# A change to a kernel

A Trainium2 kernel in raw Bass. Each change is traced through the code before it is run; then its result is given, and at the end why.

## The inputs

From the reference program:

~~~python
D_MODEL = 1024
BATCH = 1
SEQ = 1024
DEPTH = 1
DEC_BATCH = 8
DEC_SEQ = 4
PAST_LEN = 2048
PAGE_SIZE = 128
N_HEADS = 8
HEAD_DIM = 64
ATT_WIDTH = N_HEADS * HEAD_DIM
CONV_GROUPS = 8
CONV_GROUP_CH = 64
CONV_CH = CONV_GROUPS * CONV_GROUP_CH
CONV_WIDTH = 3
D_FF = 4 * D_MODEL
Q_BLOCK = 128
EPS = 1e-6
N_MOD = 6
SB_SCALE = 1.0 / math.sqrt(HEAD_DIM)
SB_BIAS_INIT = -8.0
IN_SPLITS = (ATT_WIDTH,) * 3 + (CONV_CH,) * 3 + (D_MODEL,) * 2
IN_WIDTH = sum(IN_SPLITS)
IN_OFFSETS = np.cumsum(IN_SPLITS)[:-1].tolist()
kernel_name = "stickbreak_shortconv_gated_hybrid_step"
_drawn_inputs = setup_inputs
def setup_inputs(seed: int = 0) -> dict:
    key = jax.random.key(seed)
    ks = jax.random.split(key, 24)
    n_pages = PAST_LEN // PAGE_SIZE
    n_used = DEC_BATCH * n_pages
    n_phys = n_used + max(1, n_used // 4)
    f32 = jnp.float32
    nrm = lambda k, s, scale: jax.random.normal(k, s, f32) * scale
    page_table = jax.random.permutation(ks[7], n_phys)[:n_used].reshape(DEC_BATCH, n_pages).astype(jnp.int32)
    return {
        "x_prompt": nrm(ks[0], (BATCH, SEQ, D_MODEL), 1.0),
        "x_sample": nrm(ks[1], (DEC_BATCH, DEC_SEQ, D_MODEL), 1.0),
        "c_prompt": nrm(ks[2], (BATCH, D_MODEL), 1.0),
        "c_sample": nrm(ks[3], (DEC_BATCH, D_MODEL), 1.0),
        "cache_k": nrm(ks[4], (DEPTH, n_phys, PAGE_SIZE, N_HEADS, HEAD_DIM), 1.0),
        "cache_v": nrm(ks[5], (DEPTH, n_phys, PAGE_SIZE, N_HEADS, HEAD_DIM), 1.0),
        "state_conv": nrm(ks[6], (DEPTH, DEC_BATCH, CONV_WIDTH - 1, CONV_CH), 1.0),
        "page_table": page_table,
        "rms_g1": 1.0 + nrm(ks[8], (DEPTH, D_MODEL), 0.02),
        "rms_g2": 1.0 + nrm(ks[9], (DEPTH, D_MODEL), 0.02),
        "w_ada": nrm(ks[10], (DEPTH, D_MODEL, N_MOD * D_MODEL), 0.2 * D_MODEL ** -0.5),
        "b_ada": nrm(ks[11], (DEPTH, N_MOD * D_MODEL), 0.01),
        "w_in": nrm(ks[12], (DEPTH, D_MODEL, IN_WIDTH), D_MODEL ** -0.5),
        "q_norm_g": 1.0 + nrm(ks[13], (DEPTH, HEAD_DIM), 0.02),
        "k_norm_g": 1.0 + nrm(ks[14], (DEPTH, HEAD_DIM), 0.02),
        "sb_bias": SB_BIAS_INIT + nrm(ks[22], (DEPTH, N_HEADS), 0.1),
        "conv_w": nrm(ks[15], (DEPTH, CONV_WIDTH, CONV_CH), CONV_WIDTH ** -0.5),
        "conv_b": nrm(ks[16], (DEPTH, CONV_CH), 0.01),
        "w_att_out": nrm(ks[17], (DEPTH, ATT_WIDTH, D_MODEL), ATT_WIDTH ** -0.5),
        "w_conv_out": nrm(ks[18], (DEPTH, CONV_CH, D_MODEL), CONV_CH ** -0.5),
        "w_o": nrm(ks[19], (DEPTH, D_MODEL, D_MODEL), D_MODEL ** -0.5),
        "w_mlp1": nrm(ks[20], (DEPTH, D_MODEL, D_FF), D_MODEL ** -0.5),
        "w_mlp2": nrm(ks[21], (DEPTH, D_FF, D_MODEL), D_FF ** -0.5),
    }
def setup_inputs(seed=0):
    import zlib
    import numpy as np
    out = dict(_drawn_inputs(seed))
    spreads = {}
    factors = {'cache_k': 8.0,
     'cache_v': 8.0,
     'rms_g2': 8.0,
     'b_ada': 2.856,
     'q_norm_g': 8.0,
     'k_norm_g': 2.93,
     'sb_bias': 8.0,
     'conv_b': 64.0,
     'w_att_out': 8.0,
     'state_conv': 5.905}
    for name, (base, spread) in spreads.items():
        noise = np.random.default_rng([zlib.crc32(name.encode()), seed]).standard_normal(out[name].shape)
        drawn = base * np.exp(spread * noise) if base else spread * noise
        out[name] = __import__('jax').numpy.asarray(drawn.astype(out[name].dtype))
    for name, factor in factors.items():
        out[name] = (out[name] * factor).astype(out[name].dtype)
    return out
~~~

## The kernel

This version passes the check below. Parts that the changes do not touch are left out, as marked.

~~~python
from contextlib import ExitStack
from collections import namedtuple
import numpy as np
import concourse.bass as bass
from concourse import mybir
F32 = mybir.dt.float32
F32R = mybir.dt.float32r
I32 = mybir.dt.int32
ALU = mybir.AluOpType
ACT = mybir.ActivationFunctionType
ds = bass.ds
P = 128
D = 1024
SEQ = 1024
DEC_B = 8
DEC_T = 4
NS = DEC_B * DEC_T
T = SEQ + NS
NCH = 3
CH = T // NCH
LASTP = SEQ - 2 * CH
HD = 64
# ... lines 23 to 25 left out
CONV = 512
CB = CONV // P
FF = 4096
DB = D // P
PAGES = 16
# ... lines 31 to 35 left out
GRP = 4
SCALE = 1.0 / float(np.sqrt(HD))
SMALL = {}
_at = 0
for _n, _w in (("cT", 72), ("b_ada", 48), ("g1", 8), ("g2", 8), ("conv_w", 12), ("conv_b", 4), ("gq", 1), ("gk", 1),
               ("bias8", 8), ("biasrow", 1), ("hist", 64)):
    SMALL[_n] = (_at, _at + _w)
    _at += _w
N_SMALL = _at
# ... lines 45 to 57 stand in the diff
        out += [("m1", f), ("m2", f - 1)]
    return out + [("m2", FFG - 1)]
class Plan:
    def __init__(self):
        self.where = []
# ... lines 63 to 66 left out
        for cb in range(CB):
# ... lines 68 to 70 left out
        self.merge0 = len(self.where)
        self.where += [W_MERGE + b for b in range(DB)]
        self.wo0 = len(self.where)
        self.where += [W_WO + b for b in range(DB)]
        self.mlp0 = len(self.where)
        self.m1_unit, self.m2_unit = {}, {}
        for kind, f in mlp_order():
# ... lines 78 to 86 left out
    def add(self, kind, u, c, eng, banks):
        n = len(self.groups)
        bank = banks[(n - self.base) % len(banks)]
        self.groups.append(Group(kind, u, c, bank, eng, self.counts[eng] + 1, self.held.get(bank)))
        self.counts[eng] += 1
        self.held[bank] = (eng, self.counts[eng])
        for x in u if isinstance(u, tuple) else (u,):
            self.end[x] = n + 1
# ... lines 95 to 97 left out
    def build(self):
# ... lines 99 to 110 left out
        for i in range(16):
            for c in range(NCH):
# ... lines 113 to 129 stand in the diff
                if f == 0:
                    order = [(q, c) for c in range(NCH) for q in (0, 1)] + [(q, c) for q in (2, 3) for c in range(NCH)]
# ... lines 132 to 135 left out
            else:
                for q in range(4):
                    for m in (0, 1):
                        for c in range(NCH):
                            self.add("m2", self.m2_unit[f, q], (f, q, m, c), "d", b5)
# ... lines 141 to 146 stand in the diff
STEPS = []
for _p in range(NPAIR):
    for _i in range(8):
        for _c in range((8 - _i + 3) // 4):
            _n = min(512, SEQ - P * _i - 512 * _c)
            STEPS.append(Step(_p, _i, _c, _n, P * _i + 512 * _c + _n == SEQ))
NSTEP = len(STEPS)
ITEMS = [(g, j) for g in (0, 1) for j in range(-1, PAGES)]
# ... lines 155 to 161 stand in the diff
    for k in range(TICKS):
# ... lines 163 to 171 left out
        if k in ITEM_AT and m > 1:
            TURN_AT[k] = m - 2
        elif m == NITEM and m - 1 not in TURN_AT.values():
# ... lines 175 to 180 stand in the diff
ticks()
SLOTS = ("scores", "dense_a", "sturn", "sscore", "turn", "dense_b", "ada", "av", "sav")
# ... lines 183 to 197 left out
    late = [("dense", u) for u in range(40, len(PLAN.where))]
    return out + [(a, b) for _, a, b in sorted(middle)] + late
RAW = raw_order()
RAW_OF = {x: i for i, x in enumerate(RAW)}
NRAW = 3
ADA_ORDER = [m for kind, m in RAW if kind == "ada"]
ADA_NTH = {m: i for i, m in enumerate(ADA_ORDER)}
# ... lines 205 to 212 left out
KV = kv_order()
KV_OF = {x[:2]: i for i, x in enumerate(KV)}
NKV = 3
def load_order():
    first = RAW_OF["dense", 14]
    late = RAW_OF["dense", 40]
# ... lines 219 to 230 left out
def program(nc, a):
    ctx = ExitStack()
    with ctx:
        here = [1152]
        def put(name, shape, dt, at=None):
            size = int(np.prod(shape[1:])) * 4
            if at is None:
                at = here[0]
                here[0] += (size + 31) // 32 * 32
            assert at + size <= 229344, (name, at + size)
            return nc.alloc_sbuf_tensor_at(name, shape, dt, offset=at)
        small = put("small", [P, N_SMALL], F32)
# ... lines 243 to 249 stand in the diff
        zero = put("zero", [P, 1], F32)
        eps = put("eps", [P, 1], F32)
        raw = [put(f"raw{s}", [P, 1024], F32) for s in range(NRAW)]
        wh = [put(f"wh{s}", [P, 1024], F32R) for s in (0, 1)]
        wl = [put(f"wl{s}", [P, 1024], F32R) for s in (0, 1)]
        act8 = put("act8", [P, DB, T], F32)
# ... lines 256 to 258 left out
        W = here[0]
        top = [W]
        def inw(name, shape, dt, at=None):
            if at is None:
                at = top[0]
                top[0] += (int(np.prod(shape[1:])) * 4 + 31) // 32 * 32
            return put(name, shape, dt, at=at)
# ... lines 266 to 278 left out
        gt = [inw(f"gt{s}", [P, T], F32) for s in (0, 1)]
        up_at = top[0]
        up = inw("up", [P, SEQ + 2], F32)
        us = inw("us", [P, DEC_B, 6], F32)
# ... lines 283 to 290 left out
        qrs = [inw(f"qrs{s}", [P, CH], F32, at=at_at + 1408 * (2 + s)) for s in (0, 1)]
        oyH = inw("oyH", [P, DB, T], F32R, at=W)
# ... lines 293 to 298 stand in the diff
        sc = [inw(f"sc{s}", [P, CH], F32) for s in range(3)]
        sq = [inw(f"sq{s}", [P, CH], F32) for s in (0, 1)]
        rst2 = inw("rst2", [P, T], F32)
        hs2 = inw("hs2", [P, DB, NS], F32)
        smp = [inw(f"smp{s}", [P, NS], F32) for s in (0, 1)]
        mixH = put("mixH", [P, DB, T], F32R, at=hid0)
        mixL = put("mixL", [P, DB, T], F32R, at=hid0 + 4 * DB * T)
# ... lines 306 to 312 stand in the diff
            return small[:, b + lo:e if hi is None else b + hi]
        def tb(name, rows=P, lo=0, hi=None):
            b, e = TABLES[name]
            return tables[0:rows, b + lo:e if hi is None else b + hi]
        ident = tb("ident")
        gate_dram = nc.dram_tensor("gate_scratch", (16, P, T), F32).ap()
# ... lines 319 to 331 stand in the diff
            return slice(c * CH, (c + 1) * CH)
        samp = slice(SEQ, T)
        QK_N = 24
        V0 = PLAN.phase["v"][0]
        MERGE0, WO0, MLP0 = (PLAN.phase[n][0] for n in ("merge", "wo", "mlp"))
# ... lines 337 to 339 left out
        def _(sp):
# ... lines 341 to 385 left out
            def load_gates(b):
                if b < 4:
                    sp.wait_ge(S["split_lo"], 2 * NCH)
                else:
                    sp.wait_ge(S["mix_lo"], NCH * (b - 3))
# ... lines 391 to 397 stand in the diff
            for b in range(4):
# ... lines 399 to 418 left out
        def _(pool):
            steps = [0]
            def mark(inst):
                inst.then_inc(S["pool_step"], 1)
                steps[0] += 1
# ... lines 424 to 429 stand in the diff
                i = RAW_OF["dense", u]
                free = PLAN.free_at(u)
                if free:
                    pool.wait_ge(S["dense_done"], free)
                pool.wait_ge(S[f"raw_in{i % NRAW}"], 16 * (i // NRAW + 1))
                src = raw[i % NRAW]
                mark(pool.tensor_tensor(wh[u % 2][:, :], src[:, :], zero[:, 0:1].to_broadcast([P, 1024]), ALU.add))
                pool.wait_ge(S["pool_step"], steps[0])
                pool.tensor_tensor(wl[u % 2][:, :], src[:, :], wh[u % 2][:, :].bitcast(F32), ALU.subtract)\
                    .then_inc(S["split"], 1)
# ... lines 440 to 448 left out
                pool.tensor_tensor(wvL[:, :, n], src, wvH[:, :, n].bitcast(F32), ALU.subtract).then_inc(S["split"], 1)
# ... lines 450 to 468 left out
            ends = {PLAN.free_at(u): u for u in range(14, 42)}
            for k in range(TICKS):
# ... lines 471 to 474 left out
                if k in ITEM_AT:
# ... lines 476 to 482 stand in the diff
            pe.wait_ge(S["small_in"], 48)
            pe.wait_ge(S["consts"], 1)
# ... lines 485 to 488 left out
            def three(out, triples, halfway=None):
                n, end = 0, 3 * len(triples) - 1
                for xh, xl, yh, yl in triples:
                    for x, y in ((xh, yh), (xl, yh), (xh, yl)):
                        mm = pe.matmul(out, x, y, start=n == 0, stop=n == end)
# ... lines 494 to 500 left out
            def dense(g, src_h, src_l, kts=range(DB), halfway=None):
                u, c = GROUPS[g].u, GROUPS[g].c
                pe.wait_ge(S["split"], u + 1)
                release(g)
                three(bank[GROUPS[g].bank][:, 0:CH],
                      [(*wcols(u, kt), src_h[:, kt, chunk(c)], src_l[:, kt, chunk(c)]) for kt in kts], halfway)\
                    .then_inc(S["dense_done"], 1)
            def ada(m, out):
# ... lines 509 to 516 stand in the diff
                    mm = pe.matmul(bank[c][:, 0:CH], ones[:, :], sqx[b % 2][:, chunk(c)], start=b == 0, stop=b == DB - 1)
                mm.then_inc(S["rms_done"], 1)
            pe.wait_ge(S["c_ready"], 1)
            def first_units(kt):
                pe.wait_ge(S["h_lo"], kt + 1)
                pe.wait_ge(S["h_sample"], kt + 1)
                for g in range(6):
                    u, c = GROUPS[g].u, GROUPS[g].c
                    out = bank[GROUPS[g].bank][:, 0:CH]
                    x, xl = wcols(u, kt)
                    pe.matmul(out, x, hH[:, kt, chunk(c)], start=kt == 0, stop=False)
                    pe.matmul(out, xl, hH[:, kt, chunk(c)], start=False, stop=False)
                    mm = pe.matmul(out, x, hL[:, kt, chunk(c)], start=False, stop=kt == DB - 1)
                    if kt == DB - 1:
                        mm.then_inc(S["dense_done"], 1)
            pe.wait_ge(S["split"], 2)
            for kt in range(DB):
# ... lines 534 to 544 stand in the diff
                if g >= 2:
                    pe.wait_ge(S["qk_rs"], g - 1)
                if g < 2:
                    pe.wait_ge(S["mods_done"], 16)
# ... lines 549 to 566 left out
            def scores(k):
                st = STEPS[k]
                for h in (0, 1):
                    half = slice(HD * h, HD * h + HD)
                    if k:
                        pe.wait_ge(S["beta_done"], 2 * (k - 1) + h + 1)
# ... lines 573 to 579 stand in the diff
            def turn(k):
                st = STEPS[k]
                for h in (0, 1):
# ... lines 583 to 588 left out
                    for j in range(st.n // P):
                        mm = pe.transpose(bank[4 + h][:, j * P:(j + 1) * P], beta[x % 4][:, 1 + j * P:1 + (j + 1) * P], ident)
                    mm.then_inc(S["at_done"], 1)
            def values(k):
# ... lines 593 to 605 stand in the diff
                    pe.wait_ge(S["qb_ready"], 1)
                pe.wait_ge(S["beta_done"], min(2 * k + 1, 2 * NSTEP))
# ... lines 608 to 641 left out
            def gather(g):
# ... lines 643 to 645 left out
                for p in range(NPAIR):
                    mm = pe.matmul(g_ps[:, 16 * p:16 * p + 16], osel[:, p * P:(p + 1) * P], tb("selG"), start=True, stop=True)
                mm.then_inc(S["s_g"], 1)
            for k in range(TICKS):
                if k < NSTEP:
# ... lines 651 to 656 stand in the diff
                    sample_scores(ITEM_AT[k], k)
# ... lines 658 to 672 left out
            for g in range(MERGE0, WO0):
                c = GROUPS[g].c
                if g < MERGE0 + 2 * NCH:
                    pe.wait_ge(S["split_lo"], 2 * c + (1 if GROUPS[g].kind == "ya" else 2))
                dense(g, oyH, oyL, kts=range(4) if GROUPS[g].kind == "ya" else range(4, 8))
            def rms2(n):
                b, c = GROUPS[WO0 + n].u - PLAN.wo0, GROUPS[WO0 + n].c
# ... lines 680 to 700 stand in the diff
                        pe.wait_ge(S["hid_lo"], 12 * (f + 1))
                    u = GROUPS[g].u
                    pe.wait_ge(S["split"], u + 1)
# ... lines 704 to 708 left out
        def _(act):
            steps = [0]
            def mark(inst):
                inst.then_inc(S["act_step"], 1)
                steps[0] += 1
            def own():
# ... lines 715 to 723 stand in the diff
                    act.wait_ge(S["rms_done"], b - 1)
                act.activation(sqx[b % 2][:, :], xt[:, b, :], ACT.Square).then_inc(S["squares"], 1)
            act.wait_ge(S["rms_done"], DB)
# ... lines 727 to 770 left out
            def probability(k):
                st = STEPS[k]
                for h in (0, 1):
# ... lines 774 to 777 left out
                    act.activation(beta[x % 4][:, 1:st.n + 1], bank[2 + h][:, 0:st.n], ACT.Sigmoid,
                                   bias=sm("bias8", 2 * st.p + h, 2 * st.p + h + 1), scale=SCALE).then_inc(S["beta_done"], 1)
            def sample_probability(m):
                n = NS if ITEMS[m][1] < 0 else PAGE
                act.wait_ge(S["s_z"], m + 1)
                if m >= 2:
# ... lines 784 to 790 stand in the diff
                if kind == "hc":
                    act.wait_ge(S["dense_done"], g + 1)
                    act.activation(gt[0][:, chunk(c)], ps, ACT.Copy).then_inc(S["bank_act"], 1)
                elif kind == "gate":
                    n = u - 24
                    if c == 0 and n >= 2:
                        act.wait_ge(S[f"spill{n % 2}"], 16 * (n // 2 + (CB if n % 2 else 0)))
                    if c == 0 and n == 1:
                        act.wait_ge(S["spill1"], 16 * CB)
                    act.wait_ge(S["dense_done"], g + 1)
# ... lines 801 to 806 stand in the diff
                if what == "gate":
                    act.wait_ge(S["bank_act"], GROUPS[g].at)
                    act.dma_start(gate_dram[n], gt[n % 2][:, :]).then_inc(S[f"spill{n % 2}"], 16)
# ... lines 810 to 812 left out
            def split_hi(c):
                act.wait_ge(S["o_out"], 8 * NPAIR)
                act.wait_ge(S["s_o"], 2)
                act.activation(oyH[:, 0:NPAIR, chunk(c)], act8[:, 0:NPAIR, chunk(c)], ACT.Copy).then_inc(S["split_hi"], 1)
                act.wait_ge(S["yc_in"], 16 * CB)
                act.activation(oyH[:, NPAIR:DB, chunk(c)], act8[:, NPAIR:DB, chunk(c)], ACT.Copy).then_inc(S["split_hi"], 1)
            for k in range(TICKS):
                if k < NSTEP:
# ... lines 821 to 842 stand in the diff
                b, c = GROUPS[WO0 + n].u - PLAN.wo0, GROUPS[WO0 + n].c
                act.wait_ge(S["x1_done"], n + 1)
                if n >= 2:
# ... lines 846 to 872 stand in the diff
                    f, q, c = GROUPS[g].c
                    act.wait_ge(S["dense_done"], g + 1)
# ... lines 875 to 881 left out
        def _(dve):
            steps = [0]
            ts, tt, stt, cp = dve.tensor_scalar, dve.tensor_tensor, dve.scalar_tensor_tensor, dve.tensor_copy
            def mark(inst):
                inst.then_inc(S["dve_step"], 1)
                steps[0] += 1
            def own():
                dve.wait_ge(S["dve_step"], steps[0])
            def f(t):
                return t.bitcast(F32)
            def per_sequence(col):
                return mods[:, col, 1:9].unsqueeze(2).to_broadcast([P, DEC_B, DEC_T])
            def by_sequence(t):
# ... lines 895 to 906 stand in the diff
                    ts(mods[:, m, :], ps, x, gain, ALU.add, ALU.mult).then_inc(S["mods_done"], 1)
# ... lines 908 to 913 stand in the diff
                dve.wait_ge(S["mods_done"], 2 * b + 2)
                x, t = xt[:, b, 0:SEQ], hs[b % 2]
                stt(x, x, mods[:, DB + b, 0:1], rst[:, 0:SEQ], ALU.mult, ALU.mult).then_inc(S["scaled"], 1)
# ... lines 917 to 1023 left out
                    .then_inc(S["s_o"], 1)
            def convolve(cb):
# ... lines 1026 to 1048 stand in the diff
                cb = (u - 12) // 3
                if kind == "C":
                    dve.wait_ge(S["dense_done"], g + 1)
                    dve.wait_ge(S["bank_act"], GROUPS[g - NCH].at)
                    if c < NCH - 1:
                        tt(up[:, chunk(c)], ps, gt[0][:, chunk(c)], ALU.mult).then_inc(S["bank_dve"], 1)
                        return
                    mark(cp(us[:, :, 4:6], sm("hist", 16 * cb, 16 * cb + 16).rearrange("p (b j) -> p b j", j=2)))
# ... lines 1057 to 1065 stand in the diff
                    if c == NCH - 1:
                        dve.wait_ge(S["bank_dve"], GROUPS[g].at)
                        dve.sem_inc(S["yc_ready"], 1)
            def split_lo(c):
                for n, blocks in enumerate((slice(0, NPAIR), slice(NPAIR, DB))):
                    dve.wait_ge(S["split_hi"], 2 * c + n + 1)
                    tt(oyL[:, blocks, chunk(c)], act8[:, blocks, chunk(c)], f(oyH[:, blocks, chunk(c)]), ALU.subtract)\
                        .then_inc(S["split_lo"], 1)
# ... lines 1074 to 1091 stand in the diff
                    sample_out(TURN_AT[k] // (PAGES + 1))
                    sample_gathered(TURN_AT[k] // (PAGES + 1))
# ... lines 1094 to 1100 stand in the diff
                    g = MERGE0 + 2 * n + part
                    x = act8[:, 2 * (b % 4) + part, chunk(c)]
                    dve.wait_ge(S["dense_done"], g + 1)
                    tt(x, bank[GROUPS[g].bank][:, 0:CH], x, ALU.mult).then_inc(S["bank_dve"], 1)
                dve.wait_ge(S["bank_dve"], GROUPS[MERGE0 + 2 * n + 1].at)
# ... lines 1106 to 1112 stand in the diff
            for n in range(NCH * DB):
                merged(n)
# ... lines 1115 to 1117 left out
            def gated_add(g, col, b, c, before, done=None):
                ps = bank[GROUPS[g].bank]
# ... lines 1120 to 1136 left out
            def add_wo(n):
                g = WO0 + n
                b, c = GROUPS[g].u - PLAN.wo0, GROUPS[g].c
                dve.wait_ge(S[f"x_in{b}"], 32)
                gated_add(g, 16 + b, b, c, evictions("wo", "d"), S["x1_done"] if c == 2 else None)
# ... lines 1142 to 1154 stand in the diff
                    def sample_mods(m0):
                        return mods[:, m0:m0 + DB, 1:9].unsqueeze(3).to_broadcast([P, DB, DEC_B, DEC_T])
                    by_b = hs2[:, :, :].rearrange("p k (b t) -> p k b t", b=DEC_B)
                    mark(tt(hs2[:, :, :], act8[:, :, samp], rst2[:, samp].unsqueeze(1).to_broadcast([P, DB, NS]), ALU.mult))
                    own()
# ... lines 1160 to 1182 stand in the diff
                    fg, q, c = GROUPS[g].c
                    dve.wait_ge(S["bank_act"], GROUPS[g].at)
# ... lines 1185 to 1207 left out
def lay(x):
# ... lines 1209 to 1227 left out
    def table(name):
        b, e = TABLES[name]
        return tables[:, b:e]
# ... lines 1231 to 1235 left out
    for g in (0, 1):
        valid = (new[None, :] // 4 == GRP * g + r[:, None] // 32) & (new[None, :] % 4 > r[:, None] % 4)
# ... lines 1238 to 1243 stand in the diff
    weights = np.concatenate([columns(x["w_ada"][0]), columns(x["w_in"][0]), merge, columns(x["w_o"][0]),
# ... lines 1245 to 1258 left out
    tail = res["out_tail"].transpose(1, 0, 2).reshape(CONV, 18).T
# ... lines 1260 to 1278 left out
~~~

## The check

Each version is built for the chip and then run in the instruction-level simulator with its race detector on. The run must end, and the outputs must be finite and agree with the reference within bounds. A version can fail by a data race, a semaphore race, a deadlock, NaN or inf, wrong values, a read of memory that it has not written, or a refusal by the build. The simulator fills memory that was never written with NaN and refuses most reads of bytes that still belong to an earlier tile. The race detector takes semaphore waits and drains, with what follows from them, as order. Queue order serves between TensorE's matmuls and transposes, except in the row-tile case below; on another engine it does not order a compute instruction's write after an earlier compute instruction's read, whatever the distance. It also counts as data races, when nothing orders them, two engines on one PSUM bank and 32-partition quadrant, reads included; two matmuls from different row tiles of one tiling mode into one bank and quadrant; and two Pool instructions in which different Q7 cores both read or both write the same 16 partitions, the cores being counted from each operand's start partition. A wait on an engine's compute instruction covers its earlier compute instructions. Most reads of SBUF or PSUM bytes last written under another tensor's name are refused, padding included.

## Change 1, to the kernel above

~~~diff
--- before.py
+++ after.py
@@ -45,13 +45,19 @@
 TABLES = {}
 _at = 0
 for _n, _w in (("ident", 128), ("headones", 128), ("scanmask", 513), ("trikeys", 128), ("newkeep", 66), ("newvalid", 256),
-               ("selG", 16), ("headrow", 8)):
+               ("selG", 16), ("headrow", 8), ("sel9", 9)):
     TABLES[_n] = (_at, _at + _w)
     _at += _w
 N_TABLES = _at
 W_ADA, W_IN, W_MERGE, W_WO, W_M1, W_M2 = 0, 48, 88, 96, 104, 136
 N_UNITS = 168
 Group = namedtuple("Group", "kind u c bank eng at before")
+def by_chunks(blocks):
+    return [(b, c) for c in range(NCH) for b in blocks]
+def by_blocks(blocks):
+    return [(b, c) for b in blocks for c in range(NCH)]
+MERGE_ORDER = by_blocks(range(6)) + by_chunks((6, 7))
+WO_ORDER = by_chunks((0, 1)) + by_blocks(range(2, 6)) + by_chunks((6, 7))
 def mlp_order():
     out = [("m1", 0)]
     for f in range(1, FFG):
@@ -113,17 +119,12 @@
                 self.add("gate", 24 + i, c, "a", (0, 1))
         b5 = (0, 1, 2, 3, 4)
         self.start("merge")
-        for b in range(DB):
-            for c in range(NCH):
-                self.add("ya", self.merge0 + b, c, "d", b5)
-                self.add("yb", self.merge0 + b, c, "d", b5)
+        for b, c in MERGE_ORDER:
+            self.add("ya", self.merge0 + b, c, "d", b5)
+            self.add("yb", self.merge0 + b, c, "d", b5)
         self.start("wo")
-        for b in range(6):
-            for c in range(NCH):
-                self.add("wo", self.wo0 + b, c, "d", b5)
-        for c in range(NCH):
-            for b in (6, 7):
-                self.add("wo", self.wo0 + b, c, "d", b5)
+        for b, c in WO_ORDER:
+            self.add("wo", self.wo0 + b, c, "d", b5)
         self.start("mlp")
         for kind, f in mlp_order():
             if kind == "m1":
@@ -141,6 +142,11 @@
     def free_at(self, u):
         before = u - 6 if u in (12, 13) else u - 2
         return self.end[before] if before >= 0 else 0
+SC_NTH = {}
+for _c in range(NCH):
+    for _b in range(DB if _c == 1 else 5):
+        SC_NTH[_c, _b] = len(SC_NTH)
+SC_SLOT = {_x: _n % 3 for _x, _n in SC_NTH.items()}
 PLAN = Plan()
 GROUPS = PLAN.groups
 Step = namedtuple("Step", "p i c n final")
@@ -155,7 +161,7 @@
 NITEM = len(ITEMS)
 TICKS = 51
 MIX0 = PLAN.phase["mix"][0]
-DENSE_A, DENSE_B, ITEM_AT, TURN_AT, ADA_AT = {}, {}, {}, {}, {}
+DENSE_A, DENSE_B, ITEM_AT, TURN_AT, ADA_AT, ADA_TURN_AT = {}, {}, {}, {}, {}, {}
 def ticks():
     g, m, n = MIX0, 0, 16
     end = PLAN.phase["merge"][0]
@@ -175,6 +181,7 @@
             TURN_AT[k] = m - 1
         if k % 3 != 0 and n < 48:
             ADA_AT[k] = n
+            ADA_TURN_AT[k + 1] = n
             n += 1
     assert g == end and m == NITEM and n == 48, (g, end, m, n)
     assert sorted(TURN_AT.values()) == list(range(NITEM)), TURN_AT
@@ -243,7 +250,8 @@
         tables = put("tables", [P, N_TABLES], F32)
         ones = put("ones", [P, P], F32)
         mods = put("mods", [P, NMOD * DB, 9], F32)
-        cT = put("cT", [P, DB, 9], F32)
+        cT = put("cT", [P, DB, 32], F32)
+        ada_y = [put(f"ada_y{s}", [P, P], F32) for s in (0, 1)]
         b1 = put("b1", [P, 16], F32)
         tail = put("tail", [P, CB, 18], F32)
         pages = put("pages", [1, DEC_B * PAGES], I32)
@@ -293,6 +301,7 @@
         oyL = inw("oyL", [P, DB, T], F32R, at=W + 4 * DB * T)
         h2H = inw("h2H", [P, DB, T], F32R, at=W)
         h2L = inw("h2L", [P, DB, T], F32R, at=W + 4 * DB * T)
+        h2f = inw("h2f", [P, DB, T], F32, at=W + 4 * DB * T)
         top[0] = W + 8 * DB * T
         rel = [inw(f"rel{s}", [P, CH], F32) for s in (0, 1)]
         rsq = [inw(f"rsq{s}", [P, CH], F32) for s in (0, 1)]
@@ -306,7 +315,7 @@
         hidH = [put(f"hidH{s}", [P, 4, T], F32R, at=hid0 + 32 * T * s) for s in (0, 1)]
         hidL = [put(f"hidL{s}", [P, 4, T], F32R, at=hid0 + 32 * T * s + 16 * T) for s in (0, 1)]
         bank = [ctx.enter_context(nc.psum_tensor(f"bank{b}", [P, 512], F32)) for b in range(8)]
-        sz_ps, ada_ps, st_ps, o_ps = bank[2][:, 0:P], bank[3][:, 0:9], bank[4][:, 0:P], bank[6][:, 0:P]
+        sz_ps, ada_ps, st_ps, o_ps = bank[2][:, 0:P], bank[3][:, 0:P], bank[4][:, 0:P], bank[6][:, 0:P]
         O_ps, g_ps = bank[7], bank[7][:, 0:64]
         def sm(name, lo=0, hi=None):
             b, e = SMALL[name]
@@ -319,13 +328,13 @@
         yc_dram = nc.dram_tensor("yc_scratch", (CB, P, T), F32).ap()
         S = {n: ctx.enter_context(nc.semaphore(n)) for n in """
             small_in x_in0 x_in1 x_in2 x_in3 x_in4 x_in5 x_in6 x_in7 consts raw_in0 raw_in1 raw_in2 split pool_step wv_done
-            csig c_ready squares rms_done rstd dense_done bank_dve bank_act dve_step act_step
+            csig c_ready ada_copied ada_turned conv_first squares rms_done rstd dense_done bank_dve bank_act dve_step act_step
             ada_done mods_done scaled h_hi h_lo h_sample qk_sq qk_sum qk_rs qk_ready kout vout
             z_done beta_done scan_done a_done at_done at_out av_done o_out
             qb_ready s_z s_beta s_scan s_a s_t s_at s_av s_osel s_g s_o
             kv_in0 kv_in1 kv_in2 spill0 spill1 conv_ready yc_ready tail_ready tail_out
             yc_in split_hi split_lo gate_in0 gate_in1 gate_in2 gate_in3 t1_done mix_add mix_hi mix_lo
-            x1_done squares2 rms2_done rstd2 scaled2 h2_hi h2_lo hid_hi hid_lo y_ready y_out
+            x1_done squares2 rms2_done rstd2 scaled2 h2_hi h2_lo p_scaled p_hi p_lo hid_hi hid_lo y_ready y_out
         """.split()}
         block = ctx.enter_context(nc.Block())
         def chunk(c):
@@ -391,7 +400,7 @@
                 for part in (0, 1):
                     sp.dma_start(act8[:, 2 * (b % 4) + part, :], gate_dram[2 * b + part]).then_inc(S[f"gate_in{b % 4}"], 16)
             def load_x(b):
-                sp.wait_ge(S["mix_lo"], NCH * (5 + b // 2))
+                sp.wait_ge(S["mix_lo"], (15, 18, 24, 24)[b // 2])
                 sp.dma_start(act8[:, b, :], a["xT"][:, b, :]).then_inc(S[f"x_in{b}"], 16)
             sp.wait_ge(S["spill0"], 16 * 8)
             sp.wait_ge(S["spill1"], 16 * (CB + 8))
@@ -424,6 +433,7 @@
             mark(pool.memset(zero[:, :], 0.0))
             mark(pool.memset(eps[:, :], EPS))
             mark(pool.memset(ones[:, :], 1.0))
+            mark(pool.memset(cT[:, :, :], 0.0))
             pool.wait_ge(S["pool_step"], steps[0])
             pool.sem_inc(S["consts"], 1)
             def split(u):
@@ -476,7 +486,24 @@
                     sample_a(ITEM_AT[k])
                 if k in DENSE_B and DENSE_B[k] + 1 in ends:
                     split(ends[DENSE_B[k] + 1])
-            for u in range(42, len(PLAN.where)):
+            def second_scaled(c):
+                cols = slice(c * CH, c * CH + (CH if c < 2 else LASTP))
+                pool.wait_ge(S["rstd2"], c + 1)
+                pool.wait_ge(S["x1_done"], 20 + 2 * c)
+                for b in (5, 6, 7):
+                    pool.tensor_tensor(h2f[:, b, cols], act8[:, b, cols], rst2[:, cols], ALU.mult)\
+                        .then_inc(S["p_scaled"], 1)
+                for b in (5, 6, 7):
+                    pool.wait_ge(S["p_hi"], (3 if c else 0) + b - 4)
+                    pool.tensor_tensor(h2L[:, b, cols], h2f[:, b, cols], h2H[:, b, cols].bitcast(F32), ALU.subtract)\
+                        .then_inc(S["p_lo"], 1)
+            for u in range(42, PLAN.mlp0):
+                split(u)
+            second_scaled(0)
+            split(PLAN.mlp0)
+            split(PLAN.mlp0 + 1)
+            second_scaled(2)
+            for u in range(PLAN.mlp0 + 2, len(PLAN.where)):
                 split(u)
         @block.tensor
         def _(pe):
@@ -509,8 +536,14 @@
                 i = RAW_OF["ada", m]
                 pe.wait_ge(S[f"raw_in{i % NRAW}"], 16 * (i // NRAW + 1))
                 for kt in range(DB):
-                    mm = pe.matmul(out, raw[i % NRAW][:, kt * P:(kt + 1) * P], cT[:, kt, :], start=kt == 0, stop=kt == DB - 1)
+                    at = 32 * (kt % 4)
+                    mm = pe.matmul(out[at:at + 32, :], cT[:, kt, :], raw[i % NRAW][:, kt * P:(kt + 1) * P],
+                                   start=kt < 4, stop=kt >= 4, tile_position=(0, at))
                 mm.then_inc(S["ada_done"], 1)
+            def ada_turn(m, out):
+                n = ADA_NTH[m]
+                pe.wait_ge(S["ada_copied"], n + 1)
+                pe.matmul(out[:, 0:9], ada_y[n % 2][:, :], tb("sel9"), start=True, stop=True).then_inc(S["ada_turned"], 1)
             for b in range(DB):
                 pe.wait_ge(S["squares"], b + 1)
                 for c in range(NCH):
@@ -534,11 +567,13 @@
                 for m in (kt, DB + kt):
                     if kt:
                         pe.wait_ge(S["mods_done"], ADA_NTH[m] - 1)
-                    ada(m, bank[6 + m // DB][:, 0:9])
+                    ada(m, bank[6 + m // DB][:, 0:P])
                 if kt == 0:
                     pe.wait_ge(S["rstd"], NCH)
-                    continue
-                first_units(kt - 1)
+                else:
+                    first_units(kt - 1)
+                for m in (kt, DB + kt):
+                    ada_turn(m, bank[6 + m // DB])
             first_units(DB - 1)
             def head_sums(g):
                 pe.wait_ge(S["qk_sq"], g + 1)
@@ -573,7 +608,9 @@
                     if h == 0 and k - 1 in ITEM_AT:
                         pe.wait_ge(S["s_beta"], ITEM_AT[k - 1] + 1)
                     if h == 1 and k - 1 in ADA_AT:
-                        pe.wait_ge(S["mods_done"], ADA_NTH[ADA_AT[k - 1]] + 1)
+                        pe.wait_ge(S["ada_copied"], ADA_NTH[ADA_AT[k - 1]] + 1)
+                    if h == 1 and k - 1 in ADA_TURN_AT:
+                        pe.wait_ge(S["mods_done"], ADA_NTH[ADA_TURN_AT[k - 1]] + 1)
                     at = P * st.i + 512 * st.c
                     pe.matmul(bank[2 + h][:, 0:st.n], act8[half, st.p, P * st.i:P * st.i + P],
                               act8[half, NPAIR + st.p, at:at + st.n], start=True, stop=True).then_inc(S["z_done"], 1)
@@ -593,13 +630,14 @@
                 st = STEPS[k]
                 if st.c == 0 and k:
                     pe.wait_ge(S["o_out"], 8 * st.p + st.i)
-                for h in (0, 1):
-                    pe.wait_ge(S["at_out"], 2 * k + h + 1)
-                    head = slice((2 * st.p + h) * HD, (2 * st.p + h + 1) * HD)
-                    for j in range(st.n // P):
+                pe.wait_ge(S["at_out"], 2 * k + 2)
+                for j in range(st.n // P):
+                    for h in (0, 1):
+                        head = slice((2 * st.p + h) * HD, (2 * st.p + h + 1) * HD)
                         mm = pe.matmul(o_ps[HD * h:HD * h + HD, :], vsb[:, st.i + 4 * st.c + j, head], AT[h][:, j * P:(j + 1) * P],
                                        start=st.c == 0 and j == 0, stop=st.final and j == st.n // P - 1)
-                    mm.then_inc(S["av_done"], 1)
+                        if j == st.n // P - 1:
+                            mm.then_inc(S["av_done"], 1)
             def sample_scores(m, k):
                 g, j = ITEMS[m]
                 if m == 0:
@@ -651,6 +689,9 @@
                     scores(k)
                 if k in DENSE_A:
                     dense(DENSE_A[k], hH, hL)
+                if k in ADA_TURN_AT:
+                    pe.wait_ge(S["beta_done"], min(2 * k + 2, 2 * NSTEP))
+                    ada_turn(ADA_TURN_AT[k], ada_ps)
                 if k in TURN_AT:
                     sample_turn(TURN_AT[k], k)
                 if k in ITEM_AT:
@@ -680,21 +721,29 @@
                 pe.wait_ge(S["squares2"], n + 1)
                 pe.matmul(bank[5 + c][:, 0:CH], ones[:, :], sq[n % 2][:, :], start=b == 0, stop=b == DB - 1)\
                     .then_inc(S["rms2_done"], 1)
-            pe.wait_ge(S["mix_lo"], NCH * DB)
+            def sums_during(n):
+                for x in {20: (18, 19), 21: (), 22: (), 23: (20, 21)}.get(n, (n - 1,) if n else ()):
+                    rms2(x)
             pe.wait_ge(S["s_o"], 2)
             for n in range(QK_N):
-                dense(WO0 + n, mixH, mixL, halfway=(lambda n=n: rms2(n - 1)) if n else None)
+                if n < 6:
+                    pe.wait_ge(S["mix_lo"], 20 + 2 * WO_ORDER[n][1])
+                dense(WO0 + n, mixH, mixL, halfway=lambda n=n: sums_during(n))
+            def last_sums():
+                rms2(22)
+                rms2(23)
             for g in range(MLP0, len(GROUPS)):
                 if GROUPS[g].kind == "m1":
                     f, q, c = GROUPS[g].c
                     if f == 0:
-                        pe.wait_ge(S["h2_lo"], DB * (c + 1) + (c == NCH - 1))
+                        pe.wait_ge(S["h2_lo"], (5, 13, 19)[c])
+                        pe.wait_ge(S["p_lo"], (3, 3, 6)[c])
                     u = GROUPS[g].u
                     pe.wait_ge(S["split"], u + 1)
                     release(g)
                     three(bank[GROUPS[g].bank][:, 0:CH],
                           [(*wcols(u, kt), h2H[:, kt, chunk(c)], h2L[:, kt, chunk(c)]) for kt in range(DB)],
-                          (lambda: rms2(QK_N - 1)) if g == MLP0 else None).then_inc(S["dense_done"], 1)
+                          last_sums if g == MLP0 else None).then_inc(S["dense_done"], 1)
                 else:
                     f, q, m, c = GROUPS[g].c
                     if q == m == c == 0:
@@ -715,9 +764,9 @@
                 act.wait_ge(S["act_step"], steps[0])
             act.preload_act_table_set("sigmoid_and_others")
             act.wait_ge(S["small_in"], 48)
-            act.activation(cT[:, :, :].rearrange("p k c -> p (k c)"), sm("cT"), ACT.Sigmoid).then_inc(S["csig"], 1)
+            act.wait_ge(S["consts"], 1)
+            act.activation(cT[:, :, 0:9], sm("cT").rearrange("p (k c) -> p k c", k=DB), ACT.Sigmoid).then_inc(S["csig"], 1)
             act.preload_act_table_set("natural_log_exp_and_others")
-            act.wait_ge(S["consts"], 1)
             for b in range(DB):
                 act.wait_ge(S[f"x_in{b}"], 16)
                 if b >= 2:
@@ -784,7 +833,15 @@
                     act.wait_ge(S["s_t"], m - 1)
                 act.activation(sbeta[m % 2][:, 1:n + 1], sz_ps[:, 0:n], ACT.Sigmoid, bias=sm("biasrow"), scale=SCALE)\
                     .then_inc(S["s_beta"], 1)
-            spills = {}
+            spills, firsts = {}, {}
+            def convolve_first(cb, g):
+                w, bias = sm("conv_w", cb, cb + 1), sm("conv_b", cb, cb + 1)
+                if cb:
+                    act.wait_ge(S["spill1"], 16 * cb)
+                act.wait_ge(S["bank_dve"], GROUPS[g].at)
+                act.activation(gt[1][:, 0:SEQ], up[:, 2:SEQ + 2], ACT.Identity, scale=w, bias=bias).then_inc(S["conv_first"], 1)
+                act.activation(gt[1][:, samp].rearrange("p (b t) -> p b t", b=DEC_B), us[:, :, 2:6], ACT.Identity, scale=w, bias=bias)\
+                    .then_inc(S["conv_first"], 1)
             def evict(g, k):
                 kind, u, c = GROUPS[g].kind, GROUPS[g].u, GROUPS[g].c
                 ps = bank[GROUPS[g].bank][:, 0:CH]
@@ -801,6 +858,8 @@
                     act.activation(gt[n % 2][:, chunk(c)], ps, ACT.Sigmoid).then_inc(S["bank_act"], 1)
                     if c == NCH - 1:
                         spills[k + 1] = ("gate", n, g)
+                elif kind == "C" and c == NCH - 1:
+                    firsts[k if DENSE_A.get(k) == g else k + 1] = ((u - 12) // 3, g)
                 elif kind == "B" and c == NCH - 1:
                     spills[k + 1] = ("yc", (u - 12) // 3, g)
             def spill(what, n, g):
@@ -821,22 +880,24 @@
                     probability(k)
                 if k in spills:
                     spill(*spills[k])
+                if k in firsts:
+                    convolve_first(*firsts.pop(k))
+                if k > NSTEP:
+                    split_hi(k - NSTEP - 1)
                 if k in DENSE_A:
                     evict(DENSE_A[k], k)
                 if k in ITEM_AT:
                     sample_probability(ITEM_AT[k])
                 if k in DENSE_B:
                     evict(DENSE_B[k], k)
-                if k == NSTEP + 1:
-                    split_hi(0)
+                if k in firsts:
+                    convolve_first(*firsts.pop(k))
             spill(*spills[TICKS])
             act.wait_ge(S["tail_ready"], 1)
             act.dma_start(a["tail"], tail[:, :, :]).then_inc(S["tail_out"], 16)
-            split_hi(1)
             split_hi(2)
             act.preload_act_table_set("natural_log_exp_and_others")
-            for n in range(NCH * DB):
-                b, c = n // NCH, n % NCH
+            for n, (b, c) in enumerate(MERGE_ORDER):
                 act.wait_ge(S["mix_add"], n + 1)
                 act.activation(mixH[:, b, chunk(c)], act8[:, 2 * (b % 4), chunk(c)], ACT.Copy).then_inc(S["mix_hi"], 1)
             def square2(n):
@@ -846,27 +907,45 @@
                     act.wait_ge(S["rms2_done"], n - 1)
                 act.activation(sq[n % 2][:, :], act8[:, b, chunk(c)], ACT.Square).then_inc(S["squares2"], 1)
             def inverse2(c):
-                act.wait_ge(S["rms2_done"], 18 + 2 * c + 2)
+                act.wait_ge(S["rms2_done"], 20 + 2 * c)
                 mark(act.activation(rst2[:, chunk(c)], bank[5 + c][:, 0:CH], ACT.Ln, scale=1.0 / D, bias=eps[:, :]))
                 own()
                 act.activation(rst2[:, chunk(c)], rst2[:, chunk(c)], ACT.Exp, scale=-0.5).then_inc(S["rstd2"], 1)
-            def second_hi(c):
-                n = CH if c < 2 else LASTP
-                if c == 2:
-                    act.wait_ge(S["scaled2"], 17)
-                    act.activation(h2H[:, :, samp], hs2[:, :, :], ACT.Copy).then_inc(S["h2_hi"], 1)
-                for b in range(DB):
-                    x = DB * c + b
-                    act.wait_ge(S["scaled2"], x + 1 + (c == 2))
-                    act.activation(h2H[:, b, c * CH:c * CH + n], sc[x % 3][:, 0:n], ACT.Identity, bias=mods[:, 24 + b, 0:1])\
-                        .then_inc(S["h2_hi"], 1)
-            for n in range(18):
+            seen = [0]
+            def second_hi(c, blocks):
+                for b in blocks:
+                    seen[0] += 1
+                    act.wait_ge(S["scaled2"], seen[0])
+                    if b is None:
+                        act.activation(h2H[:, :, samp], hs2[:, :, :], ACT.Copy).then_inc(S["h2_hi"], 1)
+                        continue
+                    n = CH if c < 2 else LASTP
+                    act.activation(h2H[:, b, c * CH:c * CH + n], sc[SC_SLOT[c, b]][:, 0:n], ACT.Identity,
+                                   bias=mods[:, 24 + b, 0:1]).then_inc(S["h2_hi"], 1)
+            def second_pool(c):
+                cols = slice(c * CH, c * CH + (CH if c < 2 else LASTP))
+                for b in (5, 6, 7):
+                    x = h2f[:, b, cols]
+                    act.wait_ge(S["p_scaled"], (3 if c else 0) + b - 4)
+                    mark(act.activation(x, x, ACT.Identity, scale=mods[:, 32 + b, 0:1], bias=mods[:, 24 + b, 0:1]))
+                    own()
+                    act.activation(h2H[:, b, cols], x, ACT.Copy).then_inc(S["p_hi"], 1)
+            for n in range(20):
                 square2(n)
-            for c in range(NCH):
-                square2(18 + 2 * c)
-                square2(19 + 2 * c)
-                inverse2(c)
-                second_hi(c)
+            inverse2(0)
+            second_hi(0, range(2))
+            second_pool(0)
+            second_hi(0, range(2, 5))
+            for n in (20, 21, 22):
+                square2(n)
+            inverse2(1)
+            square2(23)
+            second_hi(1, range(5))
+            inverse2(2)
+            second_hi(1, range(5, DB))
+            second_hi(2, (None, 0, 1))
+            second_pool(2)
+            second_hi(2, range(2, 5))
             x = 0
             for g in range(MLP0, len(GROUPS)):
                 if GROUPS[g].kind == "m1":
@@ -895,12 +974,18 @@
                 return t.rearrange("p (b t) -> p b t", b=DEC_B)
             dve.wait_ge(S["small_in"], 48)
             dve.wait_ge(S["csig"], 1)
-            tt(cT[:, :, :], sm("cT").rearrange("p (k c) -> p k c", k=DB), cT[:, :, :], ALU.mult).then_inc(S["c_ready"], 1)
+            tt(cT[:, :, 0:9], sm("cT").rearrange("p (k c) -> p k c", k=DB), cT[:, :, 0:9], ALU.mult).then_inc(S["c_ready"], 1)
             mark(ts(b1[:, 0:8], sm("b_ada", 8, 16), 1.0, None, ALU.add))
             mark(ts(b1[:, 8:16], sm("b_ada", 32, 40), 1.0, None, ALU.add))
             own()
+            def ada_copy(m, ps):
+                n = ADA_NTH[m]
+                dve.wait_ge(S["ada_done"], n + 1)
+                if n >= 2:
+                    dve.wait_ge(S["ada_turned"], n - 1)
+                cp(ada_y[n % 2][:, :], ps).then_inc(S["ada_copied"], 1)
             def modulation(m, ps):
-                dve.wait_ge(S["ada_done"], ADA_NTH[m] + 1)
+                dve.wait_ge(S["ada_turned"], ADA_NTH[m] + 1)
                 if 8 <= m < 16 or 32 <= m < 40:
                     x = b1[:, m - 8:m - 7] if m < 16 else b1[:, m - 24:m - 23]
                     gain = sm("g1", m - 8, m - 7) if m < 16 else sm("g2", m - 32, m - 31)
@@ -908,6 +993,8 @@
                 else:
                     ts(mods[:, m, :], ps, sm("b_ada", m, m + 1), None, ALU.add).then_inc(S["mods_done"], 1)
             for b in range(DB):
+                for m in (b, DB + b):
+                    ada_copy(m, bank[6 + m // DB][:, 0:P])
                 for m in (b, DB + b):
                     modulation(m, bank[6 + m // DB][:, 0:9])
                 dve.wait_ge(S["rstd"], NCH)
@@ -1026,23 +1113,18 @@
                 def w(j):
                     return sm("conv_w", j * CB + cb, j * CB + cb + 1)
                 y, ys = gt[1][:, 0:SEQ], by_sequence(gt[1][:, samp])
-                if cb:
-                    dve.wait_ge(S["spill1"], 16 * cb)
-                own()
-                mark(cp(tail[:, cb, 0:2], up[:, 0:2]))
-                last = cp(tail[:, cb, 2:18].rearrange("p (b j) -> p b j", j=2), us[:, :, 0:2])
-                if cb == CB - 1:
-                    last.then_inc(S["tail_ready"], 1)
-                else:
-                    mark(last)
-                mark(ts(y, up[:, 2:SEQ + 2], w(0), sm("conv_b", cb, cb + 1), ALU.mult, ALU.add))
-                mark(ts(ys, us[:, :, 2:6], w(0), sm("conv_b", cb, cb + 1), ALU.mult, ALU.add))
-                own()
+                dve.wait_ge(S["conv_first"], 2 * cb + 2)
                 mark(stt(y, up[:, 1:SEQ + 1], w(1), y, ALU.mult, ALU.add))
                 mark(stt(ys, us[:, :, 1:5], w(1), ys, ALU.mult, ALU.add))
+                mark(cp(tail[:, cb, 0:2], up[:, 0:2]))
                 own()
                 mark(stt(y, up[:, 0:SEQ], w(2), y, ALU.mult, ALU.add))
                 mark(stt(ys, us[:, :, 0:4], w(2), ys, ALU.mult, ALU.add))
+                ends = cp(tail[:, cb, 2:18].rearrange("p (b j) -> p b j", j=2), us[:, :, 0:2])
+                if cb == CB - 1:
+                    ends.then_inc(S["tail_ready"], 1)
+                else:
+                    mark(ends)
             def evict(g):
                 kind, u, c = GROUPS[g].kind, GROUPS[g].u, GROUPS[g].c
                 ps = bank[GROUPS[g].bank][:, 0:CH]
@@ -1057,9 +1139,10 @@
                     mark(tt(up[:, c * CH:SEQ], ps[:, 0:LASTP], gt[0][:, c * CH:SEQ], ALU.mult))
                     tt(us[:, :, 0:4], by_sequence(ps[:, LASTP:CH]), by_sequence(gt[0][:, samp]), ALU.mult)\
                         .then_inc(S["bank_dve"], 1)
-                    dve.wait_ge(S["bank_dve"], GROUPS[g].at)
-                    convolve(cb)
                 elif kind == "B":
+                    if c == 0:
+                        dve.wait_ge(S["bank_dve"], GROUPS[g - 1].at)
+                        convolve(cb)
                     dve.wait_ge(S["dense_done"], g + 1)
                     own()
                     tt(gt[1][:, chunk(c)], ps, gt[1][:, chunk(c)], ALU.mult).then_inc(S["bank_dve"], 1)
@@ -1074,18 +1157,23 @@
             for k in range(TICKS):
                 if k < NSTEP:
                     keep_and_scan(k)
-                if k in DENSE_A:
+                late = k in DENSE_A and GROUPS[DENSE_A[k]].kind == "B" and GROUPS[DENSE_A[k]].c == 0
+                if k in DENSE_A and not late:
                     evict(DENSE_A[k])
+                if k in ADA_TURN_AT:
+                    modulation(ADA_TURN_AT[k], ada_ps[:, 0:9])
                 if k in TURN_AT:
                     sample_turned(TURN_AT[k])
                 if k in ITEM_AT:
                     sample_scan(ITEM_AT[k])
                 if 0 < k <= NSTEP:
                     turned(k - 1)
+                if late:
+                    evict(DENSE_A[k])
                 if k in DENSE_B:
                     evict(DENSE_B[k])
                 if k in ADA_AT:
-                    modulation(ADA_AT[k], ada_ps)
+                    ada_copy(ADA_AT[k], ada_ps)
                 if 0 < k <= NSTEP and STEPS[k - 1].final:
                     out_block(k - 1)
                 if k in TURN_AT and TURN_AT[k] in (PAGES, NITEM - 1):
@@ -1094,7 +1182,7 @@
             for c in range(NCH):
                 split_lo(c)
             def merged(n):
-                b, c = n // NCH, n % NCH
+                b, c = MERGE_ORDER[n]
                 if c == 0:
                     dve.wait_ge(S[f"gate_in{b % 4}"], 32 * (b // 4 + 1))
                 for part in (0, 1):
@@ -1106,7 +1194,7 @@
                 x = act8[:, 2 * (b % 4), chunk(c)]
                 tt(x, x, act8[:, 2 * (b % 4) + 1, chunk(c)], ALU.add).then_inc(S["mix_add"], 1)
             def merged_lo(n):
-                b, c = n // NCH, n % NCH
+                b, c = MERGE_ORDER[n]
                 dve.wait_ge(S["mix_hi"], n + 1)
                 tt(mixL[:, b, chunk(c)], act8[:, 2 * (b % 4), chunk(c)], f(mixH[:, b, chunk(c)]), ALU.subtract)\
                     .then_inc(S["mix_lo"], 1)
@@ -1142,13 +1230,16 @@
                 if c < 2:
                     dve.wait_ge(S["bank_dve"], GROUPS[g].at)
                     dve.sem_inc(S["x1_done"], 1)
-            def second_lo(k, c, n):
-                b = k % DB
-                dve.wait_ge(S["h2_hi"], k + 1 + (c == 2))
-                stt(h2L[:, b, c * CH:c * CH + n], sc[k % 3][:, 0:n], mods[:, 24 + b, 0:1], f(h2H[:, b, c * CH:c * CH + n]),
+            done = [0]
+            def second_lo(c, b, n):
+                cols = slice(c * CH, c * CH + n)
+                done[0] += 1
+                dve.wait_ge(S["h2_hi"], done[0])
+                stt(h2L[:, b, cols], sc[SC_SLOT[c, b]][:, 0:n], mods[:, 24 + b, 0:1], f(h2H[:, b, cols]),
                     ALU.add, ALU.subtract).then_inc(S["h2_lo"], 1)
             def second_norm(c):
                 n = CH if c < 2 else LASTP
+                cols = slice(c * CH, c * CH + n)
                 dve.wait_ge(S["rstd2"], c + 1)
                 dve.wait_ge(S["x1_done"], 20 + 2 * c)
                 if c == 2:
@@ -1160,23 +1251,25 @@
                     mark(tt(by_b, by_b, sample_mods(32), ALU.mult))
                     own()
                     tt(by_b, by_b, sample_mods(24), ALU.add).then_inc(S["scaled2"], 1)
-                    dve.wait_ge(S["h2_hi"], 17)
+                    done[0] += 1
+                    dve.wait_ge(S["h2_hi"], done[0])
                     tt(h2L[:, :, samp], hs2[:, :, :], f(h2H[:, :, samp]), ALU.subtract).then_inc(S["h2_lo"], 1)
-                for b in range(DB):
-                    k = DB * c + b
-                    if k >= 3:
-                        dve.wait_ge(S["h2_lo"], k - 2 + (c == 2))
-                    stt(sc[k % 3][:, 0:n], act8[:, b, c * CH:c * CH + n], mods[:, 32 + b, 0:1], rst2[:, c * CH:c * CH + n],
+                blocks = range(DB) if c == 1 else range(5)
+                for b in blocks:
+                    if SC_NTH[c, b] >= 3:
+                        dve.wait_ge(S["h2_lo"], SC_NTH[c, b] - 2 + (c == 2))
+                    stt(sc[SC_SLOT[c, b]][:, 0:n], act8[:, b, cols], mods[:, 32 + b, 0:1], rst2[:, cols],
                         ALU.mult, ALU.mult).then_inc(S["scaled2"], 1)
                     if b:
-                        second_lo(k - 1, c, n)
-                second_lo(DB * c + DB - 1, c, n)
-            for n in range(18):
+                        second_lo(c, b - 1, n)
+                second_lo(c, blocks[-1], n)
+            for n in range(20):
                 add_wo(n)
-            for c in range(NCH):
-                add_wo(18 + 2 * c)
-                add_wo(19 + 2 * c)
-                second_norm(c)
+            second_norm(0)
+            for n in range(20, 24):
+                add_wo(n)
+            second_norm(1)
+            second_norm(2)
             x = 0
             for g in range(MLP0, len(GROUPS)):
                 if GROUPS[g].kind == "m1":
@@ -1238,6 +1331,7 @@
         table("newkeep")[:, 33 * g + 1:33 * g + 33] = ~valid
         table("newvalid")[0:NS, P * g:P * g + P] = valid.T
     table("selG")[:] = (r[:, None] // 32 == np.arange(16)[None, :] // 4) & (r[:, None] % 4 == np.arange(16)[None, :] % 4)
+    table("sel9")[:] = r[:, None] % 32 == np.arange(9)[None, :]
     table("headrow")[:] = (r[:, None] // 4) % NH == np.arange(NH)[None, :]
     w2 = x["w_mlp2"][0].reshape(FFG, 4, P, 4, 256).transpose(0, 3, 2, 1, 4).reshape(4 * FFG, P, 1024)
     merge = np.concatenate([columns(x["w_att_out"][0]), columns(x["w_conv_out"][0])], 2)
~~~

### Trace

1. Hunks in diff order.
 - Tables: `sel9` (9 columns), `by_chunks`, `by_blocks`, `MERGE_ORDER`, `WO_ORDER`.
 - Plan: merge and wo groups follow those orders. `SC_NTH`/`SC_SLOT` give `sc` slots.
 - Ticks: `ADA_TURN_AT[k + 1]`.
 - SBUF: `cT` widened to 32 columns, `ada_y0/1`, `h2f` over `h2L`. `ada_ps` becomes `bank[3][:, 0:P]`.
 - Semaphores: `ada_copied ada_turned conv_first p_scaled p_hi p_lo`.
 - SP: `load_x` thresholds (15, 18, 24, 24).
 - Pool: memset of `cT`, `second_scaled`.
 - PE: `ada` in four column tiles, `ada_turn`, waits in `scores`, loop order in `values`, `sums_during`, `last_sums`, m1 waits.
 - ACT: sigmoid into 9 columns, `convolve_first`, `split_hi` moved, second norm split with Pool.
 - DVE: `ada_copy`, `convolve` at B's first chunk, `late`, new orders in the second norm.
 - Host: fills `sel9`.

2. `cT` columns 9 to 31: is anyone's write missing? `mark(pool.memset(cT[:, :, :], 0.0))` precedes the `consts` increment. ACT waits `consts` before its sigmoid, DVE waits `csig`, and PE waits `consts` and `c_ready`. All 32 columns are written under the name `cT`.

3. `ada`: `at = 32 * (kt % 4)`, M=32, N=128. For kt 0..3 `start` is true, each in its own quadrant. For kt 4..7 the products add. The Trainium skill's PSUM page puts the zero region at bank × written quadrants, so the start at `at`=32 leaves quadrant 0 alone. The turn sums rows p with p%32 == c through `sel9`, giving [128 channels, 9]. The arithmetic is right.

4. `ada_y` reuse: copy n≥2 waits `ada_turned` ≥ n-1, meaning turn n-2 is done. For n=2 that is turn 0. In the prologue, bank 6 is rewritten for kt=1 only after `mods_done` ≥ 2·1-1 = 1, the modulation of block 0. PE's turn follows `first_units(kt - 1)`, which needs `h_lo`; the lines producing `h_lo` are left out, so nothing is concluded there.

5. Tick loop on bank 3: at k=2 `ada_turn` (from k=1) writes columns 0:9, then the `ada` of the same tick writes 0:128. Does PE wait for `modulation` to read first? `ada` itself waits only `raw_in`; its call site and the waits of `turn` are left out. The point stays open and is not counted as a fault. `scores` waits both `ada_copied` and `mods_done` for the previous tick's writes.

6. `values`: the new wait `at_out` ≥ 2k+2 covers both halves. The halves write partitions 0-63 and 64-127 of bank 6, different quadrants, so interleaving their groups does not clear each other's bits.

7. Convolution: ACT waits `GROUPS[g].at` for the last C chunk, then adds two to `conv_first`. DVE waits 2·cb+2 (2 for cb=0, 8 for cb=3) before it updates `y`. The next block's writes of `up` on DVE come after that wait, so ACT's reads of `up` are finished. `own()` in the B branch orders the `tail` reads of `us` before later writes.
 `split_hi` at ticks 49 and 50 now precedes that tick's evictions and waits `s_o` ≥ 2; whether the last item lies before tick 49 is decided by left-out lines.

8. Merge and loads: `MERGE_ORDER` index 14 is (4, 2), 17 is (5, 2), 18 is (6, 0), 19 is (7, 0), 23 is (7, 2). `load_x` thresholds 15, 18, 24, 24 match act8 slots 0-1, 2-3 and 4-7. Wo's first six groups wait 20, 22, 24 for chunks 0, 1, 2: 20 covers (6, 0) and (7, 0). Sound.

9. The sums of squares. `WO_ORDER`: indices 0..5 are chunks of blocks 0 and 1, 6..17 are blocks 2..5, 18 = (6, 0), 19 = (7, 0), 20 = (6, 1), 21 = (7, 1), 22 = (6, 2), 23 = (7, 2). PE runs `sums_during(n)`, which takes `{20: (18, 19), 21: (), 22: (), 23: (20, 21)}.get(n, (n - 1,) if n else ())`.
 - n=0: none. n=1: `rms2(0)`. n=10: `rms2(9)`.
 - n=18: `rms2(17)`, after which `rms2_done` = 18.
 - n=19: 19 is no key, so the default gives `rms2(18)`; `rms2_done` = 19.
 - n=20: `rms2(18)` again, `rms2_done` = 20; then `rms2(19)`, `rms2_done` = 21.
 - n=23: 20 and 21 (22, 23). `last_sums`: 22 and 23 (24, 25).
 So 18 is summed twice, and the total is 25, not 24.

10. Does anything make the second `rms2(18)` harmless? It waits `squares2` ≥ 19, already met, and `sq[0]` still holds square 18, as `square2(20)` comes later on ACT. With b=6 it has neither start nor stop, so it accumulates into `bank[5]`. Block 6 counts twice in chunk 0. The body of `rms2` has no guard.

11. The consumer: `inverse2(0)` has `act.wait_ge(S["rms2_done"], 20 + 2 * c)`, that is 20. The twentieth increment is now the duplicate `rms2(18)`, not `rms2(19)`. ACT then reads `bank[5][:, 0:CH]` with Ln, while PE's `rms2(19)` still has to write `bank[5]`, all four quadrants. Could another wait order them? `rms2(19)` waits `squares2` ≥ 20, which `square2(19)` gives before `inverse2(0)` on ACT; PE waits for nothing after the read. ACT waits for no later PE increment. Nothing orders the write and the read in either direction. The skill's PSUM page calls two engines on one bank × quadrant a collision.
 `inverse2(1)` waits 22, and the 22nd is `rms2(20)`, with `rms2(21)` into bank 6 still to come: the same fault for chunk 1. `inverse2(2)` waits 24 before the 25th, which writes bank 7.

12. The rest of the second norm, briefly. ACT's `seen` and DVE's `done` both run 5, 8, 1, 5 to 19, matching `h2_lo` (5, 13, 19); `p_lo` (3, 3, 6) matches Pool. `sc` slot 0 at `SC_NTH` 13 waits 12, enough for number 10. `h2f` is written and read under its own name before `h2L` overwrites it after `p_hi`. These hold.

13. Weighing: the duplicated sum is certain on every schedule and stands wholly in printed lines. It would also distort the norm of chunk 0, but the unordered PE write against ACT's read of bank 5 is met first, and the race detector counts it. The open points of steps 4, 5 and 7 rest on unseen lines. The forecast is a data race on bank 5, repeated on banks 6 and 7.

Verdict before the run: it fails with a data race (chance of passing: 3 in 100).

### Result

The version failed with a data race.

~~~text
PsumBankConflict: PSUM bank conflict (core 0): Activation READ(bank5) and the earlier PE WRITE(bank5) both use PSUM bank 5, partitions 0-31, and nothing orders them: the earlier instruction is PE instruction #5765 and engine Activation is only synchronized with PE instructions through #5764.
Prior Instruction I-12354 :  PE Matmult wait:S[squares2]>=20 out=[dt.float32@bank5_set:[[512, 128], [1, 352]]] in=[dt.float32@sq1_122_set:[[352, 128], [1, 352]], dt.float32@ones_51_set:[[128, 128], [1, 128]]] start_tensor_calc=False stop_tensor_calc=True tile_size=(128, 128) tile_position=(0, 0)  update:S[rms2_done]++1
Current Instruction I-18654 : ACT Activation wait:S[rms2_done]>=20 out=[dt.float32@rst2_123_set:[[1056, 128], [1, 352]]] in=[dt.float32@bank5_set:[[512, 128], [1, 352]], dt.float32@eps_60_set:[[1, 128], [1, 1]], 0.0009765625, 0] func=ActivationFunctionType.Ln  update:S[act_step]++1
~~~

## Trying a fix

Steps 9 to 11 found this. PE instruction #5765, waiting `squares2`>=20, is `rms2(19)`; ACT's wait for 20 reaches only #5764, the repeated `rms2(18)`. The map in `sums_during` needs an empty entry for 19, which restores all three thresholds and keeps the pair at 20.

~~~diff
--- before.py
+++ after.py
@@ -723,5 +723,5 @@
                     .then_inc(S["rms2_done"], 1)
             def sums_during(n):
-                for x in {20: (18, 19), 21: (), 22: (), 23: (20, 21)}.get(n, (n - 1,) if n else ()):
+                for x in {19: (), 20: (18, 19), 21: (), 22: (), 23: (20, 21)}.get(n, (n - 1,) if n else ()):
                     rms2(x)
             pe.wait_ge(S["s_o"], 2)
~~~

Each sum now runs once: counts 20, 22 and 24 fall on `rms2(19)`, `rms2(21)` and `rms2(23)`, the last writes of banks 5, 6 and 7. `square2(19)` needs count 18, which `rms2(17)` gives during n=18, so the empty entry brings no deadlock. The main risk is a hidden fault in the shared Pool and ACT norm or the MLP's left-out bank choices; the printed counts there agree. Chance of passing: 88 in 100.

The patched version passed the check.

The passing run confirms the empty entry: no repeated sum, and the three thresholds of `inverse2` again stand for finished banks. The patch cures the fault and adds no wait. It gives up only the sum placed beside group 19; `rms2(18)` and `rms2(19)` both run during group 20. By the printed code, shortening the pair at 20 to `(19,)` would also restore the counts. The patched version was not run on a chip.

## Why change 1 failed

The rule that decides is in the message: two engines on one bank and quadrant need an order, and a counting wait gives it here only if its count takes in the increment of the last sum into that bank. Before the change, `rms2(n - 1)` ran once per n, and `18 + 2 * c + 2` held.

A chip would be harmed: the skill gives `PSUM_COLLISION` with mostly wrong reads where the accesses overlap, and chunk 0 would count block 6 twice in any case (not run).

The trace in hindsight. The forecast was right; steps 9 to 11 decided it. One step is false: step 12 says "`sc` slot 0 at `SC_NTH` 13", but 13 % 3 is 1, so the slot is 1; the wait of 12 and number 10 are right. Step 5's doubt over bank 3 and step 7's over `s_o` rested on left-out lines, as does step 4's order of `ADA_NTH`; the run of the patched version settles them for this check only. The races on banks 6 and 7 follow from the code but were not reported.

To carry over. When calls that raise a counted semaphore are rescheduled, list them all in their new order, defaults of a dictionary included. Check that each item runs as often as it should and that each counting wait still takes in the last access it has to order.
